# A change to a kernel

A Trainium2 kernel in Tile. Each change is traced through the code before it is run; then its result is given, and at the end why.

## The inputs

From the reference program:

~~~python
D_MODEL = 1024
BATCH = 1
SEQ = 512
DEPTH = 1
HEAD_DIM = 64
FOX_HEADS = 8
NSA_HEADS = 8
NSA_KV_HEADS = 2
CMP_BLOCK = 32
CMP_STRIDE = 16
CMP_HIDDEN = 256
SLC_BLOCK = 64
SLC_TOPK = 16
WINDOW = 512
Q_BLOCK = 128
N_GROUPS = 4
EXPERTS_PER_GROUP = 4
N_EXPERTS = N_GROUPS * EXPERTS_PER_GROUP
TOP_K_IN_GROUP = 2
D_EXPERT = 512
RMS_EPS = 1e-6
NEG_INF = -1e30
FORCE_SCORE = 1e4
FOX_W = FOX_HEADS * HEAD_DIM
NSA_W = NSA_HEADS * HEAD_DIM
NSA_KV_W = NSA_KV_HEADS * HEAD_DIM
IN_COLS = (FOX_W, FOX_W, FOX_W, FOX_HEADS,
           NSA_W, NSA_KV_W, NSA_KV_W, NSA_KV_W, NSA_KV_W, NSA_KV_W, NSA_KV_W, 3 * NSA_HEADS,
           D_MODEL, D_MODEL)
D_IN = sum(IN_COLS)
A_HEADS = 8
A_HEAD_DIM = 64
A_WIDTH = A_HEADS * A_HEAD_DIM
DECAY_LORA = 64
ICLR_LORA = 64
DECAY_SCALE = 0.6065306597
GN_EPS = 64e-5
B_HEADS = 8
QK_NOPE_DIM = 64
QK_ROPE_DIM = 32
V_HEAD_DIM = 64
Q_LORA_RANK = 256
KV_LORA_RANK = 128
B_WIDTH = B_HEADS * V_HEAD_DIM
ROPE_THETA = 10000.0
NORM_EPS = 1e-6
def setup_inputs(seed=0):
    out = dict(first_inputs(seed))
    for name, value in second_inputs(seed + 1).items():
        if name != "x":
            out[name + "_2"] = value
    return out
def setup_inputs(seed=0):
    import zlib
    import numpy as np
    out = dict(_drawn_inputs(seed))
    spreads = {}
    factors = {'fox_q_g': 6.794,
     'fox_k_g': 3.632,
     'nsa_q_g': 7.496,
     'nsa_k_g': 5.155,
     'b_router': 8.0,
     'b_gate_2': 23.002,
     'k_k_2': 47.704,
     'gn_bias_2': 57.281,
     'g_q_2': 8.0,
     'g_kv_2': 6.847,
     'w0_2': 3.307,
     'w_decay_up_2': 5.807,
     'w_iclr_up_2': 2.775,
     'k_a_2': 8.0,
     'gn_gain_2': 8.0}
    for name, (base, spread) in spreads.items():
        noise = np.random.default_rng([zlib.crc32(name.encode()), seed]).standard_normal(out[name].shape)
        drawn = base * np.exp(spread * noise) if base else spread * noise
        out[name] = __import__('jax').numpy.asarray(drawn.astype(out[name].dtype))
    for name, factor in factors.items():
        out[name] = (out[name] * factor).astype(out[name].dtype)
    return out
~~~

## The kernel

This version passes the check below. Parts that the changes do not touch are left out, as marked.

~~~python
import math
from contextlib import ExitStack
import numpy as np
import concourse.bass as bass
import concourse.tile as tile
from concourse import mybir
from concourse._compat import with_exitstack
FT = mybir.dt.float32
FR = mybir.dt.float32r
F16 = mybir.dt.float16
BF = mybir.dt.bfloat16
I32 = mybir.dt.int32
# ... lines 13 to 22 left out
NS = 96
RA = 20
RB = 9
LA, LH, CX, GE = (4,6,3,2)
YB = 2
EM = {mybir.EngineType.PE, mybir.EngineType.DVE, mybir.EngineType.Activation}
PB = 6
# ... lines 30 to 43 left out
        bufs = {"mm": 2, "s": 2, "pt": 2, "pv": 1, "x": 1}[tag]
# ... lines 45 to 85 left out
            wh = self.wp.tile([128, m, n], FR, name="wh", bufs=self.part_bufs)
# ... lines 87 to 95 left out
        nc.tensor.matmul(out, xh, wh, start=start, stop=False)
        nc.tensor.matmul(out, xh, wl, start=False, stop=False)
        nc.tensor.matmul(out, xl, wh, start=False, stop=stop)
# ... lines 99 to 328 left out
        wh = self.pool.tile([128, 2, n], FR, name="q", bufs=8)
# ... lines 330 to 363 left out
        live = {}
# ... lines 365 to 469 left out
        return at.tile([128, NT, 512], FT, name=name, tag=tag, bufs=1)
# ... lines 471 to 516 left out
    wfh = c.wp.tile([128, 8, 32], FR, name="wh", bufs=c.part_bufs)
# ... lines 518 to 585 left out
        row.append(at.tile([128, S], FT, name="t", bufs=2))
# ... lines 587 to 726 left out
        self.c, self.at = c, at
# ... lines 728 to 750 left out
        c, nc, at = self.c, self.c.nc, self.at
# ... lines 752 to 771 left out
        c, nc, at = self.c, self.c.nc, self.at
# ... lines 773 to 789 left out
        c, nc, at = self.c, self.c.nc, self.at
# ... lines 791 to 808 left out
        c, nc, at = self.c, self.c.nc, self.at
# ... lines 810 to 848 left out
        c, nc, at = self.c, self.c.nc, self.at
# ... lines 850 to 914 left out
def route(c, I, mh, ml, x2d, td, xp, keep):
# ... lines 916 to 939 left out
    slots = keep.tile([128, NS], BF, name="slots")
    nc.gpsimd.iota(slots, pattern=[[1, NS]], base=1, channel_multiplier=0, allow_small_or_imprecise_dtypes=True)
# ... lines 942 to 1056 left out
    def slot_map(ranks, auxs, b):
        P = []
        for i in range(NT):
            p = sm.tile([128, NS], BF, name="P", bufs=8)
            if b:
                sh = sm.tile([128, 1], FT, name="sh", bufs=4)
                nc.vector.tensor_scalar(sh, ranks(i), -float(NS * b), None, op0=OP.add)
# ... lines 1064 to 1067 left out
        def rest():
            ps = c.bank("x", [NS, 5])
            for i in range(NT):
                nc.tensor.matmul(ps, P[i], auxs(i), start=i == 0, stop=i == NT - 1)
            ix = sm.tile([NS, 1], FT, name="slx")
            nc.vector.tensor_reduce(ix, ps[:, :2], axis=AX.X, op=OP.add)
            to = sm.tile([NS, 1], I32, name="slt", bufs=8)
            nc.vector.tensor_scalar(to, ix, 4096.0, None, op0=OP.add)
            wt = sm.tile([NS, 1], FT, name="slw", bufs=8)
# ... lines 1077 to 1080 left out
def experts(c, I, td, x2d, pools, R, aux, cnt, slot_map):
    nc, tc = c.nc, c.tc
    mo, raws = pools
    def room(name="xe", **kw):
        xe = mo.tile([NS, D], FT, name=name, **kw)
# ... lines 1086 to 1091 left out
    def parts(raw):
        wh = mo.tile([128, 1024], FR, name="wh", bufs=PB)
        wl = mo.tile([128, 1024], FR, name="wl", bufs=PB)
        c.split(wh, wl, raw)
        return wh, wl
    def load(w, n, k, m=None, queue=nc.sync):
        if m is None:
            r = mo.tile([128, 1024], FT, name="rawo", tag="y", bufs=YB)
        else:
            r = (raws if m < RA else mo).tile([128, 1024], FT, name="rawe", bufs=RA if m < RA else RB)
        if n < 2:
            queue.dma_start(r.rearrange("p (a n) -> p a n", a=2),
                              w[256 * k:256 * k + 256].rearrange("(p a) n -> p a n", p=128))
        else:
            queue.dma_start(r, w[128 * k:128 * k + 128])
        return r
    def channels(xe):
        xh = mo.tile([128, 8, NS], FR, name="xh", bufs=1)
        xl = mo.tile([128, 8, NS], FR, name="xl", bufs=1)
        xk = xe.rearrange("n (k p a) -> n k a p", a=2, p=128)
        for q in range(2):
            pt = c.bank("pt", [128, 4, NS])
            for k in range(4):
                nc.tensor.transpose(pt[:, k], xk[:, 2 * q + k // 2, k % 2], c.ident[:NS, :NS])
            c.split(xh[:, 4 * q:4 * q + 4], xl[:, 4 * q:4 * q + 4], pt)
        return xh, xl
    def up(x, p, k, wh, wl):
        for a in range(2):
            ws = slice(512 * a, 512 * a + 512)
            c.mm3(p, x[0][:, 2 * k + a], x[1][:, 2 * k + a], wh[:, ws], wl[:, ws], k + a == 0, k == 3 and a == 1)
    def hidden(p):
        hid = mo.tile([NS, 512], FT, name="hid", bufs=2)
        nc.scalar.activation(hid, p[0], AF.Silu)
        nc.vector.tensor_mul(hid, hid, p[1])
        return hid
    def hidden_channels(hid):
        pt = c.bank("pv", [128, 4, NS])
        for k in range(4):
            nc.tensor.transpose(pt[:, k], hid[:, 128 * k:128 * k + 128], c.ident[:NS, :NS])
        hh = mo.tile([128, 4, NS], FR, name="hh", bufs=2)
        hl = mo.tile([128, 4, NS], FR, name="hl", bufs=2)
        c.split(hh, hl, pt)
        return hh, hl
    def down(h, p, k, wh, wl):
        for a in range(2):
            ws = slice(512 * a, 512 * a + 512)
            c.mm3(p[a], h[0][:, k], h[1][:, k], wh[:, ws], wl[:, ws], k == 0, k == 3)
    def result(p, to, wt):
        y = mo.tile([NS, D], FT, name="y", bufs=YB)
        nc.scalar.activation(y[:, :512], p[0], AF.Copy, scale=wt)
        nc.scalar.activation(y[:, 512:], p[1], AF.Copy, scale=wt)
        nc.gpsimd.indirect_dma_start(out=x2d, out_offset=bass.IndirectOffsetOnAxis(ap=to, axis=0), in_=y, in_offset=None,
                                     bounds_check=S - 1, oob_is_err=False, compute_op=OP.add)
    def banks(tag):
        return [c.bank(tag, [NS, 512]) for _ in range(2)]
    w = [I[n][0] for n in ("w_gate", "w_up", "w_down")]
    pieces = []
    for e in range(17):
        pieces += [(e, n, k) for n in range(2) for k in range(4)] if e < 16 else []
        pieces += [(e - 1, 2, k) for k in range(4)] if e else []
    loaded, split = [], []
    def fetch(n, queue=nc.sync):
        while len(loaded) < min(n, len(pieces)):
            e, m, k = pieces[len(loaded)]
            loaded.append(load(w[m][e], m, k, len(loaded) % (RA + RB), queue))
    def ahead(n):
        while len(split) < min(n, len(pieces)):
            split.append(parts(loaded[len(split)]))
            fetch(len(split) + RA + RB)
    def slot(e):
        return slot_map(lambda i: R[:, i, e:e + 1], lambda i: aux[:, i, e], 0)
    fetch(RA + 6)
    rd = c.dram.tile([16, 128, NT], FT, name="rd")
    ad = c.dram.tile([16, 128, NT * 5], BF, name="ad")
    cnti = mo.tile([128, 1], I32, name="cnti", bufs=1)
    nc.vector.tensor_copy(cnti, cnt)
    at, xe = {}, {}
    rooms = [room(f"xe{a}", bufs=1) for a in range(GE)]
    with tc.manual_schedule(engines={mybir.EngineType.Pool}):
        fetch(RA + 6, nc.gpsimd)
        for e in range(GE):
            at[e] = slot(e)[1]()
            xe[e] = gather(at[e][0], rooms[e])
            if not e:
# ... lines 1176 to 1181 stand in the diff
        nc.gpsimd.tensor_copy(re, R.rearrange("p i e -> p e i"))
        nc.gpsimd.tensor_copy(ae, aux.rearrange("p i e a -> p e i a"))
        nc.sync.dma_start(rd.rearrange("e p i -> p e i"), re)
        nc.sync.dma_start(ad.rearrange("e p a -> p e a"), ae.rearrange("p e i a -> p e (i a)"))
        with tc.For_i(0, 16, 1) as e:
            ev = bass.ds(e, 1)
            r1 = mo.tile([128, NT], FT, name="r1", bufs=1)
            a1 = mo.tile([128, NT, 5], BF, name="a1", bufs=1)
            nc.sync.dma_start(r1, rd[ev].rearrange("e p i -> (e p) i"))
            nc.sync.dma_start(a1.rearrange("p i a -> p (i a)"), ad[ev].rearrange("e p a -> (e p) a"))
            for b in range(1, -(-S // NS)):
                to, wt = slot_map(lambda i: r1[:, i:i + 1], lambda i: a1[:, i], b)[1]()
                we = [v[ev].rearrange("e a b -> (e a) b") for v in w]
                x, p, pd = channels(gather(to, room(tag="y", bufs=YB))), banks("mm"), banks("s")
                for n in range(3):
                    ks = [parts(load(we[n], n, k)) for k in range(4)]
                    if n == 2:
                        h = hidden_channels(hidden(p))
                    for k in range(4):
# ... lines 1201 to 1207 stand in the diff
            if (n, k) == (0, 0):
                p = banks("mm")
            if n < 2:
                up(x[0], p[n], k, *split[j])
            else:
                if k == 0:
                    pd = banks("s" if e < 15 else "mm")
                down(h[e], pd, k, *split[j])
            for m, f in late:
                if m == j:
                    f()
            if (n, k) == (0, 1) and e + GE < 16:
                P, rest = slot(e + GE)
            if (n, k) == (1, 0) and e + GE < 16:
                at[e + GE] = rest()
                xe[e + GE] = gather(at[e + GE][0], rooms[e % GE])
            if (e, n, k) == (15, 0, 2):
                ps = c.bank("x", [NS, S])
                for i in range(NT):
                    nc.tensor.matmul(ps[:, 128 * i:128 * i + 128], P[i], c.identb, start=True, stop=True)
                PT = raws.tile([NS, S], FR, name="rawe", bufs=RA)
                nc.scalar.activation(PT, ps, AF.Copy)
            if (n, k) == (1, 3):
                hid[e] = hidden(p)
                late.append((j + (LH if e < 15 else 2), lambda e=e: h.update({e: hidden_channels(hid[e])})))
                if e < 15:
                    late.append((j + (CX if e else 0), lambda e=e: x.update({0: channels(xe[e + 1])})))
                    if not e:
                        late[-1][1]()
            if (n, k) == (2, 3) and e < 15:
                result(pd, *at[e])
        yh, yl = (raws.tile([NS, D], FR, name="rawe", bufs=RA) for _ in range(2))
        for q in range(2):
            c.split(yh[:, 512 * q:512 * q + 512], yl[:, 512 * q:512 * q + 512], pd[q], at[15][1])
    def combine(i):
        for q in range(2):
            ps = c.bank("s", [128, 512])
            qs = slice(512 * q, 512 * q + 512)
            nc.tensor.matmul(ps, PT[:, 128 * i:128 * i + 128], yh[:, qs], start=True, stop=False)
            nc.tensor.matmul(ps, PT[:, 128 * i:128 * i + 128], yl[:, qs], start=False, stop=True)
            nc.vector.tensor_add(x[i][:, qs], x[i][:, qs], ps)
        nc.gpsimd.dma_start(x2d[128 * i:128 * i + 128], x[i])
    grow = raws.tile([128, D], FT, name="rawe", bufs=RA)
    nc.gpsimd.dma_start(grow, I["g_pre_2"][None, :].to_broadcast([128, D]))
    ws = [raws.tile([128, 2, 416], FT, name="rawe", bufs=RA) for _ in range(4)]
    x = [raws.tile([128, D], FT, name="rawe", bufs=RA) for _ in range(NT)]
    with tc.manual_schedule(engines={mybir.EngineType.SP}):
        for a, k in ((False, 0), (False, 1), (True, 0), (True, 1), (False, 2), (True, 2), (False, 3), (True, 3)):
            if a:
                nc.sync.dma_start(x[k], x2d[128 * k:128 * k + 128])
            else:
                nc.sync.dma_start(ws[k], I["w_in_2"][256 * k:256 * k + 256, 2176:2592].rearrange("(k p) n -> p k n", p=128))
    return x, combine, grow, raws.tile([128, D], FT, name="rawe", bufs=RA), ws
def first_block(c, I, x2d):
    nc, tc = c.nc, c.tc
    left = ExitStack()
    c.open_weights(left, 2, 9)
    c.hp = left.enter_context(tc.tile_pool(name="hp", bufs=1, reuse_waits="tile"))
    hh = c.hp.tile([128, 8, S], FR, name="hh", tag="f16", bufs=2)
    hl = c.hp.tile([128, 8, S], FR, name="hl", tag="f16", bufs=2)
    td = c.dram.tile([S, D], FT, name="td")
    with tc.manual_schedule(engines={mybir.EngineType.PE}):
        with ExitStack() as es:
            c.small(es, "sm1")
            at = es.enter_context(tc.tile_pool(name="at", bufs=1, reuse_waits="tile"))
            mh, ml = first_mixer(c, I, at, hh, hl)
        right = ExitStack()
        rw = right.enter_context(tc.tile_pool(name="rw", bufs=1, side="right", reuse_waits="tile"))
        c.small(right, "sm2", "right")
        with tc.tile_pool(name="xr", bufs=1, side="right", reuse_waits="tile") as xp:
            routed = route(c, I, mh, ml, x2d, td, xp, rw)
    left.close()
    with tc.tile_pool(name="mo", bufs=1, reuse_waits="tile") as mo:
        early = experts(c, I, td, x2d, (mo, rw), *routed)
    return early, right
KAPPA = 0.6065306597
CH = 64
NC = S // CH
def linear_T(c, uh, ul, piece, n, ps):
    for k in range(8):
# ... lines 1288 to 1290 left out
        self.c, self.I, self.rk, self.pr = c, I, rk, pr
# ... lines 1292 to 1310 left out
        c, nc, I, rk, pr = self.c, self.c.nc, self.I, self.rk, self.pr
# ... lines 1312 to 1958 left out
~~~

## The check

Each version is built for the chip and then run in the instruction-level simulator with its race detector on. The run must end, and the outputs must be finite and agree with the reference within bounds. A version can fail by a data race, a semaphore race, a deadlock, NaN or inf, wrong values, a read of memory that it has not written, or a refusal by the build. The simulator fills memory that was never written with NaN and refuses most reads of bytes that still belong to an earlier tile. Tile gives a tile its slot at its first write; tiles of one tag take their slots in the order in which the code first writes them, while other ready work may be reordered; a deadlock over slots is found when the kernel is built.

## Change 1, to the kernel above

~~~diff
--- before.py
+++ after.py
@@ -1176,6 +1176,7 @@
                 fetch(RA + 9, nc.gpsimd)
         fetch(RA + RB, nc.gpsimd)
         most = nc.values_load(cnti[0:1, 0:1], min_val=0, max_val=S)
+    ahead(LA)
     with tc.If(most > NS):
         re = mo.tile([128, 16, NT], FT, name="re", bufs=1)
         ae = mo.tile([128, 16, NT, 5], BF, name="ae", bufs=1)
@@ -1201,7 +1202,6 @@
                         up(x, p[n], k, *ks[k]) if n < 2 else down(h, pd, k, *ks[k])
                 result(pd, to, wt)
     with tc.manual_schedule(engines=EM):
-        ahead(PB - 1)
         x, hid, h, rest, late = {0: channels(xe[0])}, {}, {}, None, []
         for j, (e, n, k) in enumerate(pieces):
             ahead(j + LA)
~~~

### Trace

1. The diff, hunk by hunk.
   - Hunk 1 adds `ahead(LA)`, that is `ahead(4)`, between `most = nc.values_load(...)` and `with tc.If(most > NS)`, outside any `manual_schedule` printed in `experts`. It touches tags `wh` and `wl` (`bufs=PB`, 6 each), `rawe`, and the lists `split` and `loaded`.
   - Hunk 2 removes `ahead(PB - 1)`, that is `ahead(5)`, from the head of the EM block.

2. Names and bytes. `ahead` needs `loaded`, filled by `fetch(RA + RB, nc.gpsimd)` to 29 entries before the new line. `split.append(parts(loaded[0]))` therefore reads a tile whose DMA is already in the code. Tags, shapes and buffer counts are unchanged, so there is no space growth. Operands are the same as those of the removed call.

3. Refills. After split 0, `fetch(30)` loads piece 29 with m = 29 % 29 = 0, so from `raws`, tag `rawe`, 20 slots. Slots 0..19 hold pieces 0..19, and piece 29 needs piece 0's slot, released by split 0, which stands before it. Splits 1 to 3 load pieces 30 to 32 in the same way. Each freed slot precedes its refill, so no wait closes on itself.

4. Do the four early tiles starve the conditional block? Their readers are `up(x[0], p[n], k, *split[j])` after the If, so four of six `wh` and four of six `wl` slots stay held throughout the loop. Two of each remain. The block runs `ks = [parts(load(we[n], n, k)) for k in range(4)]`, four first writes before any `up` in the text. With n = 0, parts 0 and 1 take the two free slots and parts 2 must wait for parts 0 to be released, whose last reader is `up(x, p[0], 0, *ks[0])`. That matmul is on PE, needs only `x`, `p` and parts 0, and does not depend on parts 2. The text order is not binding here: the If is not inside the Pool, EM or SP manual blocks, and the PE manual block of `first_block` ends before `experts` is called. Ready work may pass the stalled first write, so up 0 frees a slot for parts 2, and up 1 one for parts 3.

5. Middle and last trips. Can tag `y` (2 slots) tie this into a cycle? The order is xe, twelve loads, result y, then the next b. While parts 2 waits, loads 2 and 3 can hold both `y` slots; up 0 needs neither. `xe` is freed by the transposes of `channels`, which precede. For n = 2, parts 0 and 1 hold the two slots once n = 1's are released; `down` 0 needs `hidden_channels(hidden(p))`, which uses `hid`, `pv`, `hh`, `hl` and not `wh`, `wl` or `y`. It then releases parts 0. `result` takes `y` after the n = 2 loads are split. For b + 1, `xh` (one slot) waits on n = 1's last `up`, earlier in order. The chain moves forward at every trip, with two slots instead of six costing overlap only.

6. Back edge. All sixteen trips use the same two free slots; the tiles of one trip have their last readers within it, and the default back edge is an all-engine barrier. The four outer tiles are never written in the loop, as Tile takes a slot from the free ones.

7. The EM block. At j = 0, `ahead(0 + 4)` adds nothing and split[0] exists. At j = 1, `ahead(5)` makes split 4, in the fifth slot. At j = 2 split 5 takes the sixth; at j = 3 split 6 needs slot 0, released by `up` at j = 0, which precedes in the pinned order. In the middle, j = 50 makes split 53 after piece 47's reader at j = 47. At the end, `min(n, len(pieces))` stops at 192; j = 191 reads split[191]. The former head start of five vanished by j = 1 anyway.

8. Does pinned order cycle at the start? `channels(xe[0])` is now first, needing `xe[0]` and bank `pt`, both produced earlier. Splits 0 to 3 precede the If in code and depend only on loads. Engine choice inside `c.split` is left out; its operands match the previous call.

9. Values. The same split tiles feed the same matmuls, and accumulation order in `p` is unchanged. Neither `x2d` accesses nor bank tags move.

10. Weighing. The riskiest point is the conditional loop with two of six `wh`/`wl` slots. It closes by `up(x, p[n], k, *ks[k]) if n < 2 else down(...)`, which may run while the third part waits. A residual chance remains of a slot deadlock at build if those matmuls were pinned from outside. A pass is the forecast.

Verdict before the run: it passes the check (chance of passing: 75 in 100).

### Result

The version deadlocked.

~~~text
DeadlockException: Deadlock detected!
Tile wh_6800 (needed by I-6723, BassTileConditionalBlock from kernel.py::1180) is waiting for a slot of tag 'wh' (without tag= or offset=, a tile's tag is its name) of pool 'mo' (bufs=6); only 4 of that tag's slots are held (by wh_6699, wh_6705, wh_6711, wh_6717), but this control-flow block can't start until as many are free as its body uses.
Tile rawe_7846 (needed by I-7847, InstDMACopy from kernel.py::1103) is waiting for a slot of tag 'rawe' (without tag= or offset=, a tile's tag is its name) of pool 'rw' (bufs=20); all of that tag's slots are held by rawe_6580, rawe_6582, rawe_6584, rawe_6586, rawe_6588, rawe_6590, rawe_6592, rawe_6594, rawe_6596, rawe_6598, rawe_6600, rawe_6602, rawe_6604, rawe_6606, rawe_6608, rawe_6610, rawe_6703, rawe_6709, rawe_6715, rawe_6721.
Tile rawe_8117 (needed by I-8118, InstDMACopy from kernel.py::1103) is waiting for a slot of tag 'rawe' (without tag= or offset=, a tile's tag is its name) of pool 'mo' (bufs=9); all of that tag's slots are held by rawe_6612, rawe_6614, rawe_6616, rawe_6618, rawe_6620, rawe_6622, rawe_6656, rawe_6658, rawe_6660.
If the tiles on a line above must be live at the same time, raise bufs= for their tag or give some of them another tag.
  line 1955, in kernel: with tile.TileContext(nc) as tc:
~~~

## Trying a fix

The first message line names tag `wh` of pool `mo`: `bufs=6`, 4 held, and the conditional block at line 1180 cannot start until as many slots are free as its body uses. The four holders match splits 0 to 3 of the added `ahead(LA)`; their last readers, the `up` calls of the EM block, stand after the If. Step 4 assumed that the body could start on the two left and share them. The two `rawe` lines (20 slots in `rw`, 9 in `mo`) are likely refills queued behind stalled splits. A repair must give the body slots that no outer tile holds, for `wl` too. With `ahead(j + LA)` the outer stream needs four, so six divide into `LA` and `PB - LA`; interleaving then suits the body's two.

~~~diff
--- before.py
+++ after.py
@@ -1090,7 +1090,7 @@
                                      bounds_check=S - 1, oob_is_err=False)
         return xe
-    def parts(raw):
-        wh = mo.tile([128, 1024], FR, name="wh", bufs=PB)
-        wl = mo.tile([128, 1024], FR, name="wl", bufs=PB)
+    def parts(raw, tag="w", bufs=LA):
+        wh = mo.tile([128, 1024], FR, name=tag + "h", bufs=bufs)
+        wl = mo.tile([128, 1024], FR, name=tag + "l", bufs=bufs)
         c.split(wh, wl, raw)
         return wh, wl
@@ -1196,9 +1196,9 @@
                 x, p, pd = channels(gather(to, room(tag="y", bufs=YB))), banks("mm"), banks("s")
                 for n in range(3):
-                    ks = [parts(load(we[n], n, k)) for k in range(4)]
                     if n == 2:
                         h = hidden_channels(hidden(p))
                     for k in range(4):
-                        up(x, p[n], k, *ks[k]) if n < 2 else down(h, pd, k, *ks[k])
+                        ks = parts(load(we[n], n, k), "cw", PB - LA)
+                        up(x, p[n], k, *ks) if n < 2 else down(h, pd, k, *ks)
                 result(pd, to, wt)
     with tc.manual_schedule(engines=EM):
~~~

The block now waits on `cwh` and `cwl`, which nothing outside holds, so the four early splits no longer bar it. Four plus two slots keep the space total at six per half. The new risk is the outer stream with exactly four: split j + 3 reuses the slot of piece j - 1, whose matmuls precede it in the pinned order. In the body each third split follows the first's reader. A hidden second fault in left-out lines remains possible; a pass is likely. Chance of passing: 85 in 100.

The patched version passed the check.

The run confirms that the block starts once no outer tile holds slots of its split tags, and that four outer slots suffice; the patched version was not run on a chip. The patch cures the fault for the check and keeps the early splits. It gives up two slots of slack in the outer stream. The interleaving was not tested alone. A separate tag for the early four is another place, if space allows.

## Why change 1 failed

A Tile `If` is scheduled as one discrete unit, so the slots for its body must be free before it starts. The outer matmuls cannot pass it to free theirs: they read the `xh` of `channels(xe[0])`, a tag with one slot that the body writes first in code order. Before the change, `ahead(PB - 1)` stood after the block, so no `wh` or `wl` tile was held across it.

On a chip. The build stops while the instructions are being ordered, so no program exists and nothing reaches a chip.

The trace in hindsight. Step 4 reached the right place and closed it wrongly. It counted four of six `wh` held, then ran the body as though it had already begun: "up 0 frees a slot for parts 2". The question was whether the block could start at all, and what would free the four tiles before it.

Steps 5 and 6 built on the same false start: "two slots instead of six costing overlap only" and "the same two free slots". Step 8 checked what the early splits need, not what they hold, and its list for `channels(xe[0])` leaves out the single `xh` slot. Step 10 repeats step 4's false run when it says that the loop closes.

The refills of step 3 and the slot counts of step 7 are right. Step 7 also held the material for a repair: an outer stream that runs `LA` pieces ahead can live on four slots. The patched version relies on that and gives the body the other two under tags of its own.

To carry over. When a first write is moved ahead of a control-flow block such as a Tile `If`, and the body first writes other tiles of the same tag, count the slots held by outer tiles whose last uses cannot run before the block, because, as the message puts it, the block "can't start until as many are free as its body uses".
